# A change to a kernel

A Trainium2 kernel in Tile. Each change is traced through the code before it is run; then its result is given, and at the end why.

## The inputs

From the reference program:

~~~python
D_MODEL = 1024
BATCH = 1
SEQ = 2048
DEPTH = 1
GDN_HEADS = 8
GDN_HEAD_DIM = 128
GDN_WIDTH = GDN_HEADS * GDN_HEAD_DIM
GDN_CONV = 4
CHUNK = 64
CONV_WIDTH = 1024
SHORT_CONV = 3
MIX_WIDTH = GDN_WIDTH + CONV_WIDTH
EPS = 1e-6
PROJ_SPLITS = (
    3 * GDN_WIDTH,
    GDN_WIDTH,
    GDN_HEADS,
    GDN_HEADS,
    CONV_WIDTH,
    CONV_WIDTH,
    CONV_WIDTH,
    CONV_WIDTH,
)
PROJ_WIDTH = sum(PROJ_SPLITS)
kernel_name = "hybrid_gdn_shortconv_block"
_drawn_inputs = setup_inputs
def setup_inputs(seed: int = 0) -> dict:
    key = jax.random.key(seed)
    ks = jax.random.split(key, 12)
    f32 = jnp.float32
    x = jax.random.normal(ks[0], (BATCH, SEQ, D_MODEL), f32)
    norm_in_w = 1.0 + 0.02 * jax.random.normal(ks[1], (DEPTH, D_MODEL), f32)
    w_in = jax.random.normal(ks[2], (DEPTH, D_MODEL, PROJ_WIDTH), f32) * D_MODEL ** -0.5
    conv_qkv_w = jax.random.normal(ks[3], (DEPTH, GDN_CONV, 3 * GDN_WIDTH), f32) * GDN_CONV ** -0.5
    A_log = jnp.log(jax.random.uniform(ks[4], (DEPTH, GDN_HEADS), f32, minval=1.0, maxval=16.0))
    dt = jnp.exp(jax.random.uniform(ks[5], (DEPTH, GDN_HEADS), f32,
                                    minval=math.log(1e-3), maxval=math.log(1e-1)))
    dt_bias = dt + jnp.log(-jnp.expm1(-dt))
    gdn_norm_w = 1.0 + 0.02 * jax.random.normal(ks[6], (DEPTH, GDN_HEAD_DIM), f32)
    conv_w = jax.random.normal(ks[7], (DEPTH, SHORT_CONV, CONV_WIDTH), f32) * SHORT_CONV ** -0.5
    conv_b = 0.01 * jax.random.normal(ks[8], (DEPTH, CONV_WIDTH), f32)
    w_out = jax.random.normal(ks[9], (DEPTH, MIX_WIDTH, D_MODEL), f32) * MIX_WIDTH ** -0.5
    final_norm_w = 1.0 + 0.02 * jax.random.normal(ks[10], (D_MODEL,), f32)
    return {"x": x, "norm_in_w": norm_in_w, "w_in": w_in, "conv_qkv_w": conv_qkv_w,
            "A_log": A_log, "dt_bias": dt_bias, "gdn_norm_w": gdn_norm_w,
            "conv_w": conv_w, "conv_b": conv_b, "w_out": w_out,
            "final_norm_w": final_norm_w}
def setup_inputs(seed=0):
    import zlib
    import numpy as np
    out = dict(_drawn_inputs(seed))
    spreads = {}
    factors = {'norm_in_w': 2.811, 'gdn_norm_w': 7.763, 'conv_b': 8.0, 'final_norm_w': 2.923}
    for name, (base, spread) in spreads.items():
        noise = np.random.default_rng([zlib.crc32(name.encode()), seed]).standard_normal(out[name].shape)
        drawn = base * np.exp(spread * noise) if base else spread * noise
        out[name] = jnp.asarray(drawn.astype(out[name].dtype))
    for name, factor in factors.items():
        out[name] = (out[name] * factor).astype(out[name].dtype)
    return out
~~~

## The kernel

This version passes the check below. Parts that the changes do not touch are left out, as marked.

~~~python
import math
from contextlib import ExitStack
import concourse.bass as bass
import concourse.tile as tile
from concourse import mybir
from concourse.masks import make_identity
from concourse._compat import with_exitstack
F32 = mybir.dt.float32
F32R = mybir.dt.float32r
F16 = mybir.dt.float16
BF16 = mybir.dt.bfloat16
I32 = mybir.dt.int32
AF = mybir.ActivationFunctionType
ALU = mybir.AluOpType
AX = mybir.AxisListType
P = 128
EPS = 1e-6
NT4 = 6
PSUM = bass.MemoryType.PSUM
# ... lines 20 to 28 stand in the diff
def is_ap(x):
    return hasattr(x, "tensor") and hasattr(x, "ap")
class Clock:
    def __init__(self):
        self.t = dict.fromkeys(ORDER, 0.0)
        self.dma = {"SP": 0.0, "ACT": 0.0}
        self.wr, self.rd, self.last = {}, {}, {}
        self.func = None
        self.n = 0
        self.rows = {}
    def box(self, ap):
        ten = ap.tensor
        name = ten.name
        row = self.rows.get(name)
        if row is None:
            row = 0
            if ap.space != DRAM:
                row = 1
                for n in list(ten.shape)[1:]:
                    row *= n
            self.rows[name] = row
        pat = list(ap.ap)
        off = ap.offset
        if row:
            p0, f0 = divmod(off, row)
            p1 = p0 + pat[0][1]
            pat = pat[1:]
        else:
            p0, p1, f0 = 0, 1, off
        f1 = f0 + 1
        for step, n in pat:
            f1 += abs(step) * (n - 1)
        return name, p0, p1, f0, f1
    @staticmethod
    def run_of(ap):
        run, rest = 1, list(ap.ap)
        if ap.space != DRAM:
            rest = rest[1:]
        for step, n in reversed(rest):
            if step == run:
# ... lines 69 to 79 left out
    def parts(self, a, k):
# ... lines 81 to 86 left out
        for key, v in k.items():
            if key == "accum_out":
# ... lines 89 to 105 left out
    def cost(self, eng, op, outs, ins, a, k):
# ... lines 107 to 122 left out
        if eng == "ACT":
# ... lines 124 to 127 left out
            if "accum_out" in k:
# ... lines 129 to 150 left out
    def emit(self, eng, op, a, k):
# ... lines 152 to 156 left out
        if op == "dma_start":
# ... lines 158 to 164 left out
            self.dma[eng] = max(self.dma[eng], start + 1.5) + n * size / (RATE[eng] * run / (run + 700)) + 0.1
# ... lines 166 to 203 left out
def hybrid_layer_kernel(ctx, tc, x, norm_in_w, w_in, conv_qkv_w, A_log, dt_bias, gdn_norm_w,
# ... lines 205 to 207 left out
    PE, ACT, DVE, POOL, SP = (Engine(clk, r, k) for r, k in zip(
        (nc.tensor, nc.scalar, nc.vector, nc.gpsimd, nc.sync), ORDER))
    T, D = x.shape[-2], x.shape[-1]
    H = A_log.shape[-1]
    G = conv_b.shape[-1] // P
    KD = D // P
    KT = KD // 2
# ... lines 215 to 217 left out
    CB = BLK // P
    KM = H + G
# ... lines 220 to 222 left out
    assert BLK == 512 and KT == 4 and T == 2 * HALF
# ... lines 224 to 231 left out
    colc = colb + G * P
    colh = colc + G * P
    colzc = colh + G * P
# ... lines 235 to 244 left out
    dram = ctx.enter_context(tc.tile_pool(name="dram", bufs=1, space=DRAM))
# ... lines 246 to 256 left out
    def spawn(gen, prio=2):
        seq[0] += 1
        tasks.append([prio, seq[0], 0.0, gen])
        tasks.sort(key=lambda t: (t[0], t[1]))
    def mark(*key):
        done.add(key)
        marks[0] += 1
    def step(t):
        before = clk.n, marks[0]
# ... lines 266 to 280 left out
    def idle(until=None):
# ... lines 282 to 284 left out
        if not wakes:
            raise RuntimeError(f"nothing left to wait for at {now()}: "
# ... lines 287 to 293 left out
    def need(*keys):
        while not all(k in done for k in keys):
            yield None
    def wait_for(*keys):
        stall(lambda: all(k in done for k in keys))
    def do(fn, *a, back=BACK, lead=None, **k):
        e = fn.eng
        lead = LEAD[e] if lead is None else lead
        while True:
            t = clk.ready(e, a, k)
            cur, q = now(), clk.t[e]
            late = t > (cur if lead < 0 else max(cur, q)) + lead
            if not late and q <= cur + back:
                break
            yield max(t - max(lead, 0.0) if late else 0.0, q - back, cur + 0.1)
        fn(*a, **k)
# ... lines 310 to 331 left out
            where[tag] = clk.last.get(name, 0.0)
            slots[kind].append(tag)
        marks[0] += 1
    def t4(name):
        tag = earliest("t4")
        t_ = tp.tile([P, HALF + 3], F32, tag=tag, name=name)
        where[t_.tensor.name] = "t4", tag
        return t_
    def room(n=1):
        while len(slots["t4"]) < n:
            yield None
    free4 = rel
    def either(n=512):
        return POOL if max(now(), clk.t["POOL"]) + 0.2 + 0.0026 * n <= \
            max(now(), clk.t["DVE"]) + 1.0 + 0.001 * n else DVE
    mixd = dram.tile([T // P, P, KM, P], F32, name="mixd")
    zd = dram.tile([2 * H, P, HALF], F32, name="zd")
    NR = 4
    QW = BLK // NR
    x1d = dram.tile([7, P, KT, NR, 2, QW], F16, name="x1d")
    x0d = dram.tile([7, P, KT, NR, 2, QW], F16, name="x0d")
    wod = [dram.tile([P, 2, D], F16, name=f"wod{k}") for k in range(KM)]
    once = hd.tile([P, NC, P], F32, tag="vp", name="once")
    rows_a, rows_b, mid = once[:, 0, :], once[:, 1, :], once[:, 2, :]
    xt0 = []
    for n in range(2 * CB):
        x2 = hd.tile([P, NC * P], F32, tag=("kq", "NA")[n // CB] + str(n // 2 % 2), name="x2", bufs=2)
        xt0.append(x2[:, 0:D])
    nexpA = const([P, H], "nexpA")
    dtb = const([P, H], "dtb")
    n1, n2, n3 = 4 * 3 * H, 3 * G, G
    for i in range(CB):
        SP.dma_start(xt0[i], xf[i * P:(i + 1) * P, :])
        if i == 0:
            SP.dma_start(rows_b[0:KD, :], norm_in_w[0].rearrange("(t c) -> t c", c=P))
            SP.dma_start(rows_b[KD:KD + 1, :], gdn_norm_w)
    plan, pairs = [], []
    def pair(kind, half, i):
        c = {"kq": (colk, colq), "vz": (colv, colz), "ca": (colc, colh), "cb": (colb, colzc)}[kind]
# ... lines 371 to 380 stand in the diff
            order.append((half, h))
            pair("kq", half, h)
            if grp == 0 and i == 0:
                plan.append(("gates", half, 0, None))
            n, m = PLAN[qt][i]
            for c in convs[:n]:
                pair(*c)
            pair("vz", half, h)
            for c in convs[n:n + m]:
                pair(*c)
            convs = convs[n + m:]
        QOF += [qt] * (len(pairs) - n0)
        for p in range(n0, len(pairs)):
            if half == 0:
                WID.append(len(prep))
                prep.append(p)
            else:
                WID.append(WID[pairs.index((0,) + pairs[p][1:])])
    NP = len(prep)
    NA_ = QOF.count(0)
    last_of = [len(QOF) - 1 - QOF[::-1].index(qt) for qt in range(4)]
    raws, ops = {}, {}
    cred.update(raw=2, rawb=2, G1=1, G2=1, G3=1, G4=1, G7=1)
    wsc = const([P, NP, 5], "wsc")
    WG = 2 * KT * P
    wcd = [dram.tile([P, 7 * WG], F16, name=f"wc{n}") for n in range(NP)]
    junk_sq = const([P, D], "junk_sq", BF16)
    def rtag(w):
        return "rawb" if w < NA_ and w % 2 else "raw"
    def fetch_one(p, j):
        raw = wst.tile([P, KD, P], F32, tag=rtag(p), name="raw", bufs=2)
        col = pairs[prep[p]][3][j]
        raws[p, j] = raw
        return raw, w_in_v[:, :, col:col + P]
    cred["raw"] -= 2
    for j in (1, 0):
        SP.dma_start(*fetch_one(0, j))
    mark("raw", 0)
    def fetcher():
        for p in range(1, NP):
            for j in (1, 0):
                yield from hold(rtag(p))
                raw, src = fetch_one(p, j)
                yield from do(SP.dma_start, raw, src)
# ... lines 425 to 434 left out
    after = const([P, P], "after")
# ... lines 436 to 461 left out
        yield from do(DVE.tensor_scalar, o, r, gain, None, op0=ALU.mult)
# ... lines 463 to 475 left out
        yield from do(DVE.tensor_reduce, m1, m, axis=AX.X, op=ALU.max)
# ... lines 477 to 506 left out
        DVE.tensor_copy(fold[:, a * 32:(a + 1) * 32], fold[:, 0:32])
    S_all = const([P, H, P], "S_all")
    Wt = [const([P, NC, P], f"Wt{i}") for i in range(1)]
    for w in Wt:
        POOL.memset(w, 0.0)
    Vt = const([P, NC, 64], "Vt")
    POOL.memset(Vt, 0.0)
    halo = const([P, 3 * H, 3], "halo")
    halo_c = const([P, G, 2], "halo_c")
    X11, X21, XT2, X22, XT1, XT4, XT3 = range(7)
    xop = [hp.tile([P, KT, NR, 2, QW], F16, tag=f"X{o}", name="xop") for o in range(7)]
    def split16(dst, src):
        src = src.rearrange("p (r w) -> p r w", r=NR)
        yield from do(ACT.activation, dst[:, :, 0], src, AF.Copy)
        yield from do(either().tensor_tensor, dst[:, :, 1], src, dst[:, :, 0], op=ALU.subtract)
    def norm_tile(xx, junk):
        ss = sm.tile([P, 1], F32, tag="s2", name="s2", bufs=4)
        yield from do(ACT.activation, junk, xx, AF.Square, accum_out=ss)
        yield from do(DVE.tensor_scalar, ss, ss, 1.0 / D, EPS, op0=ALU.mult, op1=ALU.add)
        rs = sm.tile([P, 1], F32, tag="rs", name="rs", bufs=4)
        yield from do(POOL.tensor_tensor, rs, ss, nhalf_pow[:, 0:1], op=ALU.pow)
        yield from do(DVE.tensor_scalar, xx, xx, rs, None, op0=ALU.mult)
    def sx_of(kt):
        return cols_x[:, kt:kt + 1]
    def first_x():
        junk = hd.tile([P, 2, D], BF16, tag="nb", name="junk")
        for i in range(CB):
            now_all(norm_tile(xt0[i], junk[:, i % 2]))
        for i in range(CB, 2 * CB):
            SP.dma_start(xt0[i], xf[i * P:(i + 1) * P, :])
        load_rows()
        keep = [t4("xf") for _ in range(4)]
        kept = lambda k: keep[k // 2][:, (k % 2) * BLK:(k % 2 + 1) * BLK]
        def trans(pt, k, b):
            for i in range(CB):
                yield from do(PE.transpose, pt[:, i * P:(i + 1) * P],
                              xt0[b * CB + i][:, k * P:(k + 1) * P], ident)
        def block0():
            for k in range(KD):
                pt = yield from acq("t")
# ... lines 547 to 552 stand in the diff
        def block1():
            for i in range(CB, 2 * CB):
                yield from norm_tile(xt0[i], junk[:, i % 2])
            for kt in range(KT):
                a = hd.tile([P, 2, BLK], F32, tag="E", name="xa", bufs=2)
                c = [hd.tile([P, BLK], F32, tag="kst", name="xc", bufs=4) for _ in range(2)]
                f11, f21, f22, t1, t2, t3 = kept(kt), kept(kt + KT), a[:, 0], a[:, 1], c[0], c[1]
                pt = yield from acq("t")
# ... lines 561 to 566 stand in the diff
                              op0=ALU.mult, op1=ALU.subtract)
                yield from do(DVE.scalar_tensor_tensor, t3, pt, sx_of(kt), f22,
                              op0=ALU.mult, op1=ALU.subtract)
                rel(pt)
                yield from do(either().tensor_tensor, t2, f22, t1, op=ALU.subtract)
                for o, f in ((XT2, t2), (X22, f22), (XT1, t1)):
                    yield from split16(xop[o][:, kt], f)
                    mark("x", 0, o, kt)
                yield from do(either().tensor_tensor, f21, f21, t2, op=ALU.subtract)
                for o, f in ((XT4, f21), (XT3, t3)):
                    yield from split16(xop[o][:, kt], f)
                    mark("x", 0, o, kt)
            for x_ in keep:
                free4(x_)
            mark("x0")
        spawn(block0(), 0)
        spawn(block1(), 1)
    def later_x():
        yield from need(("x0",), ("rows",))
        xs = [hd.tile([P, NC * P], F32, tag="kq1", name="x2", bufs=2) for _ in range(2)]
        ovs = []
        for _ in range(2):
            o16 = hd.tile([P, NC * P], F32, tag="NA1", name="o16", bufs=2)
            ovs.append(o16.bitcast(F16)[:, 0:14 * QW].rearrange("p (o s w) -> p o s w", o=7, s=2))
        for r in range(NR):
            for j in range(2):
                t0 = HALF + j * BLK + r * QW
                yield from do(SP.dma_start, xs[j], xf[t0:t0 + P, :], lead=0.0)
            for j in range(2):
                yield from norm_tile(xs[j], junk_sq)
            for kt in range(KT):
                a = hd.tile([P, 4, QW], F32, tag="osq", name="xa")
                c = hd.tile([P, 3, QW], F32, tag="on", name="xc")
                ov = ovs[kt % 2]
                f11, f21, f22, t1, t2, t3, t4_ = [a[:, i] for i in range(4)] + [c[:, i] for i in range(3)]
                pt = yield from acq("t")
                for n, (kk, j) in enumerate(((kt, 0), (kt + KT, 0), (kt + KT, 1), (kt, 1))):
                    yield from do(PE.transpose, pt[:, n * P:(n + 1) * P], xs[j][:, kk * P:(kk + 1) * P], ident)
                yield from do(ACT.activation, f11, pt[:, 0:P], AF.Copy, scale=sx_of(kt))
                yield from do(ACT.activation, a[:, 1:3].rearrange("p a b -> p (a b)"), pt[:, P:3 * P],
                              AF.Copy, scale=sx_of(kt + KT))
                yield from do(DVE.scalar_tensor_tensor, t1, pt[:, 3 * P:], sx_of(kt), f11,
                              op0=ALU.mult, op1=ALU.subtract)
                yield from do(DVE.scalar_tensor_tensor, t3, pt[:, 3 * P:], sx_of(kt), f22,
                              op0=ALU.mult, op1=ALU.subtract)
                rel(pt)
                yield from do(ACT.activation, ov[:, 0:4, 0], a, AF.Copy)
                yield from do(either(QW).tensor_tensor, t2, f22, t1, op=ALU.subtract)
                yield from do(either().tensor_tensor, ov[:, 0:4, 1], a, ov[:, 0:4, 0], op=ALU.subtract)
                yield from do(either(QW).tensor_tensor, t4_, f21, t2, op=ALU.subtract)
                yield from do(ACT.activation, ov[:, 4:7, 0], c, AF.Copy)
                yield from do(either(3 * QW).tensor_tensor, ov[:, 4:7, 1], c, ov[:, 4:7, 0], op=ALU.subtract)
                yield from do(SP.dma_start, x1d[:, :, kt, r].rearrange("o p s w -> p o (s w)"),
                              ov.rearrange("p o s w -> p o (s w)"), lead=-1.0)
        mark("x1d")
    STORED = (X11, X21, X22, XT1, XT2, XT3, XT4)
    def store_x():
        for i, o in enumerate(PRODUCTS):
            yield from need(("x0",), (8 + i, 0))
            yield from do(ACT.dma_start, x0d[o].rearrange("p k r s w -> p (k r s w)"),
                          xop[o].rearrange("p k r s w -> p (k r s w)"))
        mark("x0d")
    def reload_x():
        yield from need(("x0d",))
        for qt in range(1, 4):
            for o in PRODUCTS:
                yield from need(("free", qt - 1, o))
# ... lines 634 to 640 stand in the diff
    def hold(kind):
        while cred[kind] == 0:
            yield None
        cred[kind] -= 1
    held = {}
    def scales():
        for p in range(NP):
            if p >= NA_:
                yield from need(("go", p))
            yield from need(("raw", p))
            s2, inv1, rho = (wsc[:, p, j:j + 1] for j in (1, 2, 4))
# ... lines 652 to 661 stand in the diff
            yield from do(DVE.tensor_scalar, rho, s2, inv1, None, op0=ALU.mult)
            yield from do(DVE.tensor_scalar, wsc[:, p, 2:4], wsc[:, p, 2:4], isx, None, op0=ALU.mult)
            mark("s", p)
    def parts_of(p):
        r1, r2 = raws[p, 0], raws[p, 1]
        return r1[:, 0:KT], r1[:, KT:KD], r2[:, 0:KT], r2[:, KT:KD]
    def gtag(w, tag):
        if w < NA_:
            return tag
        return {"G1": "G1", "G2": "G2", "G7": "G4", "G3": "G1", "G4": "G2"}[tag]
    def prepare_hi():
        for p in range(NP):
            yield from need(("s", p))
            s1, s2 = wsc[:, p, 0:1], wsc[:, p, 1:2]
            for tag, dep, nk in (("G1", "s", KD), ("G2", "st", KT), ("G7", "st", KT), ("G3", "st", KD), ("G4", "a12", KT)):
                yield from need((dep, p))
                yield from hold(gtag(p, tag))
                g = wst.tile([P, 2, nk, P], F16, tag=gtag(p, tag), name="g", bufs=1)
                src = {"G1": lambda: raws[p, 0], "G2": lambda: held[p][:, 0], "G7": lambda: held[p][:, 1],
                       "G3": lambda: raws[p, 1], "G4": lambda: parts_of(p)[1]}[tag]()
                yield from do(ACT.activation, g[:, 0], src, AF.Copy, scale=s2 if tag == "G3" else s1)
                held[p, tag] = g, src
                mark("h", p, tag)
    def prepare_lo():
        def keep(g, at, p, tag):
# ... lines 687 to 693 stand in the diff
        def low(p, tag, js, at):
            yield from need(("h", p, tag))
            g, src = held.pop((p, tag))
            s = wsc[:, p, 1:2] if tag == "G3" else wsc[:, p, 0:1]
            yield from do(DVE.scalar_tensor_tensor, g[:, 1], src, s, g[:, 0], op0=ALU.mult, op1=ALU.subtract)
            if p < NA_:
                for o, j in enumerate(js):
                    ops[p, j] = lambda k, s, o=o: g[:, s, o * KT + k, :]
                    mark("w", p, j)
            spawn(keep(g, at, p, tag), 2)
        for p in range(NP):
            yield from need(("s", p))
            rho = wsc[:, p, 4:5]
            A11, A12, A21, A22 = parts_of(p)
            st = wst.tile([P, 2, KT, P], F32, tag="st", name="st")
            held[p] = st
            yield from low(p, "G1", (0, 1), 0)
            yield from do(DVE.scalar_tensor_tensor, st[:, 1], A21, rho, A11, op0=ALU.mult, op1=ALU.subtract)
            yield from do(either().tensor_tensor, A21, A21, A22, op=ALU.add)
            yield from do(DVE.scalar_tensor_tensor, st[:, 0], A21, rho, A11, op0=ALU.mult, op1=ALU.subtract)
            mark("st", p)
            yield from do(either().tensor_tensor, A12, A12, st[:, 0], op=ALU.subtract)
            mark("a12", p)
            yield from low(p, "G2", (2,), 2)
            yield from low(p, "G7", (3,), 3)
            yield from low(p, "G3", (4, 5), 4)
            rel(rtag(p))
            yield from low(p, "G4", (6,), 6)
            rel(rtag(p))
            del raws[p, 0], raws[p, 1], held[p]
            if p == NA_ - 1:
                mark("first")
        mark("prepared")
    BIG = [("rawb", 2), ("rawb", 2), ("G3", 1)]
    SMALL = ["G7"]
    def reload_w():
        yield from need(("first",))
        nb = ns = 0
        for p in range(NA_, len(pairs)):
            src = wcd[WID[p]]
            for js, at, n in (((0, 1), 0, 2), ((2, 3), 2, 2), ((4, 5), 4, 2), ((6,), 6, 1)):
                for tag in {0: ("G1",), 2: ("G2", "G7"), 4: ("G3",), 6: ("G4",)}[at]:
# ... lines 736 to 743 left out
                g = wst.tile([P, n * WG], F16, tag=tag, name="gr", bufs=bufs)
                yield from do(SP.dma_start, g, src[:, at * WG:(at + n) * WG])
                if js == (2, 3):
                    v = g.rearrange("p (o s k c) -> p o s k c", o=2, s=2, k=KT)
                    for o, j in enumerate(js):
                        ops[p, j] = lambda k, s, v=v, o=o: v[:, o, s, k, :]
                else:
                    v = g.rearrange("p (s k c) -> p s k c", s=2, c=P)
                    for o, j in enumerate(js):
                        ops[p, j] = lambda k, s, v=v, o=o: v[:, s, o * KT + k, :]
# ... lines 754 to 767 left out
    def product(ps, p, half, j, start, stop=True):
# ... lines 769 to 772 left out
        for kt in range(KT):
            wait_for(("x", QOF[p], o, kt))
            for a, b in ((0, 0), (0, 1), (1, 0)):
                mm(psv, w(kt, a), xop[o][:, kt, :, b], start=start and kt == 0 and a + b == 0,
                   stop=stop and kt == KT - 1 and a == 1,
# ... lines 778 to 782 left out
    def quad(p, last_use):
        half = pairs[p][0]
# ... lines 785 to 811 left out
        spawn(chain(y, d), 0)
        spawn(sums(d), 0)
        for j in range(7):
# ... lines 815 to 830 left out
            else:
                for jj, g in ((1, "G1"), (2, "G2"), (3, "G7"), (5, "G3"), (6, "G4")):
                    if j == jj:
                        spawn(give(p, g), 0)
# ... lines 835 to 845 left out
    def gate_weights():
        raw = wst.tile([P, KD, 2 * H], F32, tag="wgr", name="wgr")
        yield from do(SP.dma_start, raw, w_in_v[:, :, colba:colba + 2 * H])
        ss = sm.tile([P, 2], F32, tag="wss", name="wss")
        pt = yield from acq("t")
        yield from do(ACT.activation, pt[:, 0:KD * 2 * H], raw.rearrange("p k c -> p (k c)"), AF.Square,
                      accum_out=ss[:, 0:1])
        yield from do(PE.matmul, pt[:, 0:1], ones, ss[:, 0:1], start=True, stop=True)
# ... lines 854 to 861 left out
    def gates(half):
# ... lines 863 to 865 left out
        for b in range(2):
            kind = "d"
            ps = take(kind)
            todo = [(X11, 0), (X21, KT)] if b == 0 else [(X11, 0), (XT1, 0), (X22, KT)]
            mms = [(o, k0, kt, s) for o, k0 in todo for kt in range(KT) for s in range(2)]
            for n, (o, k0, kt, s) in enumerate(mms):
                wait_for(("x", half, o, kt))
                mm(ps[0:4 * H, :].rearrange("p (r w) -> p r w", r=NR), wg[:, k0 + kt, :], xop[o][:, kt, :, s], start=n == 0, stop=n == len(mms) - 1)
            def evac(ps=ps, b=b):
# ... lines 875 to 877 left out
                if b:
                    spawn(gates_post(half, rows), 0)
            spawn(evac(), 0)
# ... lines 881 to 905 left out
        yield from do(ACT.activation, e, ab, AF.Exp, scale=-1.0)
        yield from do(DVE.tensor_scalar, ab, e, 2.0, None, op0=ALU.add)
        yield from do(DVE.reciprocal, ab, ab)
        s = small("s")
        yield from do(DVE.tensor_tensor, s, e, ab, op=ALU.mult)
        z = small("e")
        yield from do(DVE.tensor_tensor, z, s, s, op=ALU.mult)
# ... lines 913 to 917 left out
        yield from do(DVE.scalar_tensor_tensor, p, s, 2.0, p, op0=ALU.mult, op1=ALU.mult)
        yield from do(DVE.scalar_tensor_tensor, p, y, 0.0, p, op0=ALU.max, op1=ALU.add)
        g = small("s")
        yield from do(DVE.tensor_tensor, g, p, nexpA.unsqueeze(2).to_broadcast([P, H, NC]), op=ALU.mult)
        yield from do(DVE.tensor_scalar, beta, beta, 1.0, None, op0=ALU.add)
# ... lines 923 to 970 left out
    def conv_k(half, h, c1, c2, p, st):
        idx = order.index((half, h))
        st["kq"] = {}
        def make(b):
# ... lines 975 to 982 left out
            st["kq"][b] = hd.tile([P, CB, 2, P], F32, tag="kq" + side(idx), name="kq", bufs=2)
            mark("kqt", half, h, b)
            return st["kq"][b][:, :, 0, :], ("k", half, h, b)
        yield from taps(half, H + h, c1, [lambda: make(0), lambda: make(1)], p, 0, ("c1", p))
    def conv_q(half, h, c2, p, st):
        def make(b):
            yield from need(("kqt", half, h, b))
            return st["kq"][b][:, :, 1, :], ("q", half, h, b)
# ... lines 991 to 1001 left out
        yield from do(ACT.activation, z, z, AF.Silu, scale=sc_of(p, 3))
# ... lines 1003 to 1005 left out
    def sumsq(acc, src):
        yield from do(ACT.activation, junk_sq[:, 0:P], src, AF.Square, accum_out=acc)
    def gdn(half, h, st):
# ... lines 1009 to 1016 left out
        yield from do(SP.dma_start, E, gd[0, h:h + 1].to_broadcast([P, NC, P]), lead=0.0)
        yield from do(POOL.affine_select, out=E, in_=E, pattern=[[0, NC], [1, P]], compare_op=ALU.is_ge,
                      fill=-1e30, base=0, channel_multiplier=-1)
# ... lines 1020 to 1022 left out
        kqs = st["kq"]
# ... lines 1024 to 1028 left out
        ksts, NAs = {}, {}
        def kq(c):
            return kqs[c // CB][:, c % CB]
        def NA(c):
            return NAs[c // CB][:, c % CB]
        def decayed(c0, pq):
            for i in range(2):
                c = c0 + i
                yield from do(DVE.scalar_tensor_tensor, NA(c),
# ... lines 1038 to 1044 left out
        for b in range(2):
# ... lines 1046 to 1048 left out
            kst = ksts[b] = hd.tile([P, CB, P], F32, tag="kst", name="kst", bufs=4)
            sl = slice(b * CB, (b + 1) * CB)
            pk = yield from acq("t")
            for i in range(CB):
                yield from do(PE.transpose, pk[:, i * P:(i + 1) * P], kq(b * CB + i)[:, 0, :], ident)
# ... lines 1054 to 1064 left out
            NAs[b] = hd.tile([P, CB, 2, P], F32, tag="NA" + side(idx), name="NA", bufs=2)
            for c0 in range(b * CB, b * CB + CB, 2):
                pq = yield from acq("t")
                for i in range(2):
                    c = c0 + i
                    yield from do(PE.matmul, pq[:, i * 256:(i + 1) * 256], kq(c)[:, 0, :],
                                  kq(c).rearrange("p a i -> p (a i)"), start=True, stop=True)
                yield from decayed(c0, pq)
            for a in range(4):
                r0 = a * 32
                yield from do(SP.dma_start, nd[a, sl].rearrange("c r x -> r c x"),
                              NAs[b][r0:r0 + 32, :, 0, r0:r0 + 32], lead=0.0)
# ... lines 1077 to 1081 left out
        for a in range(4):
            yield from do(SP.dma_start, nb[a * npart:(a + 1) * npart].rearrange("p r x -> p (r x)"),
                          nd.rearrange("a c r x -> (a c) (r x)"), lead=0.0)
        mark("nbr", idx)
        W = Wt[0]
        spawn(invert(nb, W, idx), 1)
        sq = hd.tile([P, NC, P], F32, tag="E", name="sq", bufs=2)
        for b in range(2):
            sl = slice(b * CB, (b + 1) * CB)
            yield from do(DVE.transpose, sq[:, sl], kqs[b][:, :, 1, :])
            yield from do(ACT.activation, sq[:, sl], sq[:, sl], AF.Square)
# ... lines 1093 to 1095 left out
        yield from do(SP.dma_start, qe, gd[1, h:h + 1].to_broadcast([P, NC, P]), lead=0.0)
# ... lines 1097 to 1117 left out
        for a, q0 in ((0, 0), (2, 0), (1, 32)):
            r0 = a * 32
            yield from do(DVE.transpose, V[r0:r0 + 32, :, q0:q0 + 32], W[r0:r0 + 32, :, r0:r0 + 32])
        Q = hd.tile([P, NC, 64], F32, tag="Q", name="Q")
        N1 = NC * 32
        for a in (0, 2):
            p0, p1 = a * 32, a * 32 + 32
            pq = yield from acq("t")
            for c in range(NC):
                yield from do(PE.matmul, pq[p1:p1 + 32, c * 32:(c + 1) * 32], NA(c)[p0:p0 + 32, 0, p1:p1 + 32],
# ... lines 1128 to 1130 left out
            rel(pq)
        for a in (0, 2):
            p0, p1 = a * 32, a * 32 + 32
            pq = yield from acq("t")
            for c in range(NC):
                yield from do(PE.matmul, pq[p0:p0 + 32, c * 32:(c + 1) * 32], Q[p1:p1 + 32, c, 0:32],
                              W[p1:p1 + 32, c, p1:p1 + 32], start=True, stop=True)
                if a == 0:
                    yield from do(PE.matmul, pq[p1:p1 + 32, c * 32:(c + 1) * 32], W[p1:p1 + 32, c, p1:p1 + 32],
                                  Q[p1:p1 + 32, c, 0:32], start=True, stop=True)
            yield from do(ACT.activation, W[p0:p0 + 32, :, p1:p1 + 32],
                          pq[p0:p0 + 32, 0:N1].rearrange("p (c i) -> p c i", i=32), AF.Copy)
            if a == 0:
                yield from do(ACT.activation, V[p1:p1 + 32, :, 0:32],
                              pq[p1:p1 + 32, 0:N1].rearrange("p (c i) -> p c i", i=32), AF.Copy)
            rel(pq)
        pq = yield from acq("t")
        for c in range(NC):
            yield from do(PE.matmul, pq[64:128, c * 64:(c + 1) * 64], NA(c)[0:64, 0, 64:128], V[0:64, c, :],
                          start=True, stop=True)
        yield from do(ACT.activation, Q[64:128], pq[64:128, 0:NC * 64].rearrange("p (c i) -> p c i", i=64), AF.Copy)
        rel(pq)
        pq = yield from acq("t")
        for c in range(NC):
            yield from do(PE.matmul, pq[0:64, c * 64:(c + 1) * 64], Q[64:128, c, :], W[64:128, c, 64:128],
                          start=True, stop=True)
        yield from do(ACT.activation, W[0:64, :, 64:128], pq[0:64, 0:NC * 64].rearrange("p (c i) -> p c i", i=64),
                      AF.Copy)
        rel(pq)
        S = S_all[:, h, :]
        for b in range(2):
            po = yield from acq("o")
            po = po.rearrange("p (c i) -> p c i", i=P)
            for i in range(CB):
                c = b * CB + i
                first = half == 0 and c == 0
                pr = yield from acq("r")
                pa, pu, pe = pr[:, 0:P], pr[:, P:2 * P], pr[:, 2 * P:3 * P]
                r = sm.tile([P, P], F32, tag="r", name="r")
# ... lines 1170 to 1189 stand in the diff
    def gdn_post(half, h, b, po, qss):
        idx = order.index((half, h))
        nq = CB * 4
        sl = slice(b * nq, (b + 1) * nq)
        if idx or b:
            yield from need(("post", idx if b else idx - 1, 1 - b))
        pov = po.rearrange("p c i -> p (c i)")
        oc = hd.tile([P, BLK], F32, tag="oc", name="oc")
        yield from do(ACT.activation, oc, pov, AF.Copy, back=9.0)
        rel(po)
        if idx == 0:
            yield from need(("x1d",))
        ocv = oc.rearrange("p (a i) -> p a i", i=32)
        osq = hd.tile([P, nq, 32], F32, tag="osq", name="osq")
        on = hd.tile([P, nq, 32], F32, tag="on", name="on")
        yield from do(ACT.activation, osq, ocv, AF.Square)
        yield from do(DVE.transpose, on, osq)
        op = sm.tile([P, nq], F32, tag="op", name="op")
        yield from do(DVE.tensor_reduce, op, on, axis=AX.X, op=ALU.add)
        yield from do(DVE.scalar_tensor_tensor, op, qss[:, sl], EPS * P * P, op, op0=ALU.mult, op1=ALU.add)
        pt = yield from acq("t")
        yield from do(PE.matmul, pt[:, 0:nq], fold, op, start=True, stop=True)
        oss = sm.tile([P, nq], F32, tag="oss", name="oss")
        yield from do(DVE.tensor_scalar, oss, pt[:, 0:nq], 1.0 / P, EPS * EPS * P, op0=ALU.mult, op1=ALU.add)
        rel(pt)
        yield from do(POOL.tensor_tensor, oss, oss, nhalf_pow[:, 0:1].to_broadcast([P, nq]), op=ALU.pow)
        yield from need(("z", half, h))
        zb = hd.tile([P, BLK], F32, tag="on", name="zb")
        yield from do(SP.dma_start, zb, zd[idx][:, b * BLK:(b + 1) * BLK])
        yield from do(DVE.transpose, osq, oss.unsqueeze(2).to_broadcast([P, nq, 32]))
        yield from do(either().tensor_tensor, ocv, ocv, osq, op=ALU.mult)
        yield from do(DVE.scalar_tensor_tensor, zb, oc, gnw, zb, op0=ALU.mult, op1=ALU.mult)
        t0 = half * NC + b * CB
        yield from do(SP.dma_start, mixd[t0:t0 + CB, :, h, :].rearrange("t p i -> p t i"),
                      zb.rearrange("p (t i) -> p t i", i=P))
        mark("post", idx, b)
    def invert(nb, W, idx):
        npart = 4 * NC
        X = hd.tile([P, 8, 32], F32, tag="nbx", name="nbx")
# ... lines 1229 to 1240 left out
        for a in range(4):
            yield from do(SP.dma_start, wd.rearrange("a c (r g) x -> g (a c) r x", g=4)[a],
                          X[a * npart:(a + 1) * npart], lead=0.0)
        if idx:
            yield from need(("rec", idx - 1, 1))
        for a in range(4):
            r0 = a * 32
            yield from do(SP.dma_start, W[r0:r0 + 32, :, r0:r0 + 32], wd[a].rearrange("c r x -> r c x"), lead=0.0)
        mark("w", idx)
    cst = {}
    def conv_a(half, g, c1, c2, p):
        yield from need(("c1", p), ("c2", p), ("rows",))
        w = sm.tile([P, 4], F32, tag="wq", name="wc", bufs=6)
        yield from do(DVE.tensor_scalar, w[:, 0:3], cols_a[:, n1 + g:n1 + n2:G], sc_of(p, 2), sc_of(p, 3),
# ... lines 1255 to 1280 left out
        yield from do(ACT.activation, zc, zc, AF.Silu, scale=sc_of(p, 3))
        yield from do(either(HALF).tensor_tensor, y, y, zc, op=ALU.mult)
# ... lines 1283 to 1293 left out
    def prep_wo():
        yield from need(("prepared",))
        yield from hold("G1")
        ss = sm.tile([P, KM], F32, tag="wos", name="wos", bufs=1)
        for k in range(KM):
            r = wst.tile([P, D], F32, tag="raw", name="wor", bufs=2)
            yield from do(SP.dma_start, r, w_out_v[:, k, :])
            yield from do(ACT.activation, junk_sq, r, AF.Square, accum_out=ss[:, k:k + 1])
        s1 = sm.tile([P, 1], F32, tag="m1", name="wo1", bufs=1)
        yield from do(DVE.tensor_reduce, s1, ss, axis=AX.X, op=ALU.add)
# ... lines 1304 to 1332 left out
    def load_mix():
        yield from need(*[("mixc", 0, g) for g in range(G)],
                        *[("post", order.index((0, H - 1)), b) for b in range(2)])
        for t in range(NT):
            if t == NC:
                yield from need(*[("post", 2 * H - 1, b) for b in range(2)], *[("mixc", 1, g) for g in range(G)])
# ... lines 1339 to 1348 left out
    def split_mix():
        for t in range(NT):
            yield from need(("mr", t, 0))
            ss = sm.tile([P, 2], F32, tag="mss", name="mss")
            for h in range(2):
                yield from need(("mr", t, h))
                yield from do(ACT.activation, junk_sq, mraw[t, h], AF.Square, accum_out=ss[:, h:h + 1])
            pt = yield from acq("t")
            yield from do(PE.matmul, pt[:, 0:2], ones_b, ss.bitcast(BF16)[:, 1::2], start=True, stop=True)
# ... lines 1358 to 1367 left out
            for h in range(2):
                m = hd.tile([P, 2, KM // 2 * P], F16, tag=("kq", "NA")[t % 2] + "10"[t // 2 % 2], name="mm", bufs=2)
# ... lines 1370 to 1377 left out
    def load_res():
        yield from need(("quads",))
        for t in range(NT):
            yield from need(("mix", t % 2, 1))
            if t >= 4:
                yield from need(("outd", t - 4))
            res[t] = wst.tile([P, D], F32, tag=("raw", "rawb")[t % 2], name="res", bufs=2)
            yield from do(SP.dma_start, res[t], xf[t * P:(t + 1) * P, :])
            mark("res", t)
    def finish(t, n, ps):
        yield from need(("res", t))
        xx = res[t][:, n * NW:(n + 1) * NW]
        yield from do(DVE.scalar_tensor_tensor, xx, ps, msc[:, t, 1:2], xx, op0=ALU.mult, op1=ALU.add, back=9.0)
        rel(ps)
        yield from do(ACT.activation, junk_sq[:, 0:NW], xx, AF.Square, accum_out=stat[:, n, t:t + 1])
        if n < NN - 1:
            return
        ss = stat[:, 0, t:t + 1]
        for m in range(1, NN):
            yield from do(DVE.tensor_tensor, ss, ss, stat[:, m, t:t + 1], op=ALU.add)
        yield from do(DVE.tensor_scalar, ss, ss, 1.0 / D, EPS, op0=ALU.mult, op1=ALU.add)
        yield from do(POOL.tensor_tensor, ss, ss, nhalf_pow[:, 0:1], op=ALU.pow)
        yield from need(("fnw",))
        for m in range(NN):
            c = slice(m * NW, (m + 1) * NW)
            yield from do(DVE.scalar_tensor_tensor, res[t][:, c], res[t][:, c], ss, fnw[0][:, c],
                          op0=ALU.mult, op1=ALU.mult)
            yield from do(SP.dma_start, outf[t * P:(t + 1) * P, c], res[t][:, c])
        mark("outd", t)
    fnw = [None]
    def load_fnw():
        yield from need(("quads",))
        fnw[0] = wst.tile([P, D], F32, tag="G3", name="fnw", bufs=1)
        yield from do(SP.dma_start, fnw[0], final_norm_w.rearrange("(a d) -> a d", a=1).to_broadcast([P, D]))
        mark("fnw")
    spawn(fetcher(), 0)
    first_x()
    spawn(scales(), 0)
    spawn(prepare_hi(), 1)
# ... lines 1417 to 1423 stand in the diff
    spawn(prep_wo(), 2)
    spawn(load_wo(), 1)
    spawn(load_mix(), 1)
    spawn(split_mix(), 1)
    sts = {}
    for n, (kind, half, i, p) in enumerate(plan):
        if kind == "gates":
            gates(half)
            continue
        end = p == len(pairs) - 1
        last = p in last_of
        for w in range(NA_, NP):
            if p >= NA_ and w - NA_ <= 1 + PACE * (p - NA_):
                mark("go", w)
        stall(lambda: len(slots["t4"]) >= (3 if kind == "vz" else 2))
        acc = t4("vacc")[:, 0:HALF] if kind == "vz" else None
        if kind == "kq":
            st = sts[half, i] = {}
            spawn(gdn(half, i, st), 1)
        c1, c2 = quad(p, last)
        if kind == "kq":
            spawn(conv_k(half, i, c1, c2, p, st), 1)
            spawn(conv_q(half, i, c2, p, st), 1)
        elif kind == "vz":
            spawn(conv_v(half, i, c1, acc, p, sts[half, i]), 2)
            spawn(gate_z(half, i, c2, p), 2)
        elif kind == "ca":
            spawn(conv_a(half, i, c1, c2, p), 3)
        elif kind == "cb":
            spawn(conv_b_(half, i, c1, c2, p), 3)
    mark("quads")
    spawn(load_res(), 1)
    spawn(load_fnw(), 2)
    def mm_out(t, k, ps, ns):
        wait_for(("wo", k), ("mix", t, k // (KM // 2)))
        m = mixs[t, k // (KM // 2)]
        kk = k % (KM // 2)
        for a, b in ((0, 0), (0, 1), (1, 0)):
            for n in ns:
# ... lines 1463 to 1465 left out
    for ts in groups:
# ... lines 1467 to 1471 left out
        for n in range(NN):
            for t in ts:
# ... lines 1474 to 1476 left out
                spawn(finish(t, n, pss[t][n]), 0)
# ... lines 1478 to 1514 left out
~~~

## The check

Each version is built for the chip and then run in the instruction-level simulator with its race detector on. The run must end, and the outputs must be finite and agree with the reference within bounds. A version can fail by a data race, a semaphore race, a deadlock, NaN or inf, wrong values, a read of memory that it has not written, or a refusal by the build. The simulator fills memory that was never written with NaN and refuses most reads of bytes that still belong to an earlier tile. Tile gives a tile its slot at its first write; tiles of one tag take their slots in the order in which the code first writes them, while other ready work may be reordered; a deadlock over slots is found when the kernel is built.

## Change 1, to the kernel above

~~~diff
--- before.py
+++ after.py
@@ -20,9 +20,13 @@
 DRAM = bass.MemoryType.DRAM
 BACK = 1.2
 DRAIN, SEM = 0.2, 0.06
-SAFE = -4.0
-RATE = {"SP": 330e3, "ACT": 200e3}
-PLAN = (((4, 0), (2, 0), (1, 0), (1, 0)), ((2, 0),) * 4, ((2, 0),) * 4, ((1, 0), (1, 0), (1, 1), (0, 4)))
+SAFE = -6.0
+XL = -4.0
+RL = -0.4
+RATE = {"SP": 330e3, "ACT": 250e3}
+GA = 5
+PLAN = (((4, 0), (3, 0), (2, 0), (1, 0)), ((2, 0), (3, 0), (2, 0), (3, 0)),
+        ((1, 0), (2, 0), (1, 0), (2, 0)), ((0, 0), (1, 0), (1, 0), (0, 4)))
 PACE = 0.8
 LEAD = {"PE": -0.4, "ACT": 0.0, "DVE": 0.0, "POOL": 0.0, "SP": -2.0}
 ORDER = ("PE", "ACT", "DVE", "POOL", "SP")
@@ -371,10 +375,10 @@
         plan.append((kind, half, i, len(pairs)))
         pairs.append((half, kind, i, (c[0] + i * P, c[1] + i * P)))
     order, QOF, WID, prep = [], [], [], []
-    HH, GG = H // 2, G // 2
+    HH = H // 2
     for qt in range(4):
         grp, half = divmod(qt, 2)
-        convs = [(f, half, grp * GG + g) for g in range(GG) for f in ("ca", "cb")]
+        convs = [(f, half, g) for g in (range(GA, G) if grp else range(GA)) for f in ("ca", "cb")]
         n0 = len(pairs)
         for i in range(HH):
             h = grp * HH + i
@@ -547,6 +551,7 @@
                 yield from trans(pt, k, 0)
                 o = xop[X11 if k < KT else X21]
                 yield from do(ACT.activation, kept(k), pt, AF.Copy, scale=sx_of(k))
+                mark("xk", k)
                 rel(pt)
                 yield from split16(o[:, k % KT], kept(k))
                 mark("x", 0, X11 if k < KT else X21, k % KT)
@@ -561,6 +566,7 @@
                 yield from trans(pt, kt + KT, 1)
                 yield from do(ACT.activation, f22, pt, AF.Copy, scale=sx_of(kt + KT))
                 rel(pt)
+                yield from need(("xk", kt), ("xk", kt + KT))
                 pt = yield from acq("t")
                 yield from trans(pt, kt, 1)
                 yield from do(DVE.scalar_tensor_tensor, t1, pt, sx_of(kt), f11,
@@ -634,7 +640,7 @@
                 src = x1d[STORED.index(o)] if qt % 2 else x0d[o]
                 xop[o] = hp.tile([P, KT, NR, 2, QW], F16, tag=f"X{o}", name="xop")
                 yield from do(ACT.dma_start, xop[o].rearrange("p k r s w -> p (k r s w)"),
-                              src.rearrange("p k r s w -> p (k r s w)"))
+                              src.rearrange("p k r s w -> p (k r s w)"), lead=XL)
                 for kt in range(KT):
                     mark("x", qt, o, kt)
     PRODUCTS = (X11, X21, XT2, XT3, XT1, XT4, X22)
@@ -652,10 +658,10 @@
             ss = sm.tile([P, 2], F32, tag="wss", name="wss")
             for j in range(2):
                 yield from do(ACT.activation, junk_sq, raws[p, j].rearrange("p k c -> p (k c)"),
-                              AF.Square, accum_out=ss[:, j:j + 1], lead=SAFE if p else None)
+                              AF.Square, accum_out=ss[:, j:j + 1], lead=SAFE if p > 1 else None)
             pt = yield from acq("t")
             yield from do(PE.matmul, pt[:, 0:2], ones_b, ss.bitcast(BF16)[:, 1::2], start=True, stop=True,
-                          lead=-3.0 if p else None)
+                          lead=-3.0 if p > 1 else None)
             yield from pow2_below(wsc[:, p, 0:2], pt[:, 0:2], 8192.0)
             rel(pt)
             yield from do(DVE.reciprocal, wsc[:, p, 2:4], wsc[:, p, 0:2])
@@ -687,7 +693,7 @@
             n = 1
             for d in g.shape[1:]:
                 n *= d
-            yield from do((ACT if p < NA_ else SP).dma_start, wcd[p][:, at * WG:at * WG + n], g.rearrange("p s k c -> p (s k c)"))
+            yield from do(SP.dma_start, wcd[p][:, at * WG:at * WG + n], g.rearrange("p s k c -> p (s k c)"))
             mark("kept", p, tag)
             if p >= NA_:
                 rel(gtag(p, tag))
@@ -1170,20 +1176,20 @@
                 if first:
                     yield from do(DVE.tensor_scalar, r, vp[:, c, :], -1.0, None, op0=ALU.mult, back=9.0)
                 else:
-                    yield from do(PE.matmul, pa, kq(c)[:, 0, :], S, start=True, stop=True)
+                    yield from do(PE.matmul, pa, kq(c)[:, 0, :], S, start=True, stop=True, lead=RL)
                     yield from do(DVE.scalar_tensor_tensor, r, pa, dec[:, 0, h, c:c + 1], vp[:, c, :],
                                   op0=ALU.mult, op1=ALU.subtract, back=9.0)
-                    yield from do(PE.matmul, po[:, i, :], S, kq(c)[:, 1, :], start=True, stop=False)
-                yield from do(PE.matmul, pu, W[:, c, :], r, start=True, stop=True)
+                    yield from do(PE.matmul, po[:, i, :], S, kq(c)[:, 1, :], start=True, stop=False, lead=RL)
+                yield from do(PE.matmul, pu, W[:, c, :], r, start=True, stop=True, lead=RL)
                 u = sm.tile([P, P], F32, tag="u", name="u")
                 yield from do(ACT.activation, u, pu, AF.Copy, back=9.0)
-                yield from do(PE.matmul, pe, ksts[b][:, i, :], u, start=True, stop=True)
+                yield from do(PE.matmul, pe, ksts[b][:, i, :], u, start=True, stop=True, lead=RL)
                 if first:
                     yield from do(DVE.tensor_copy, S, pe, back=9.0)
                 else:
                     yield from do(DVE.scalar_tensor_tensor, S, S, dec[:, 2, h, c:c + 1], pe,
                                   op0=ALU.mult, op1=ALU.add, back=9.0)
-                yield from do(PE.matmul, po[:, i, :], u, NA(c)[:, 1, :], start=first, stop=True)
+                yield from do(PE.matmul, po[:, i, :], u, NA(c)[:, 1, :], start=first, stop=True, lead=RL)
                 rel(pr)
             mark("rec", idx, b)
             spawn(gdn_post(half, h, b, po, qss), 1)
@@ -1417,7 +1423,7 @@
     spawn(prepare_lo(), 1)
     spawn(gate_weights(), 1)
     spawn(use_rows(), 1)
-    spawn(later_x(), 2)
+    spawn(later_x(), 1)
     spawn(reload_x(), 1)
     spawn(store_x(), 3)
     spawn(reload_w(), 1)
~~~

### Trace

**Step 1. The hunks.**
- Constants: `SAFE` -6.0, new `XL`, `RL`, `GA = 5`, `RATE["ACT"]`, a new `PLAN`. They touch emission order and the conv pair counts.
- `convs`: group 0 gets g = 0..4, group 1 gets g = 5..7; `GG` is removed. Touches `pairs`, `QOF`, `WID`, `NP`, `NA_`, `wsc`, `wcd`.
- `block0`: `mark("xk", k)` after the write of `kept(k)`; tag "t4" tiles `keep`.
- `block1`: `need(("xk", kt), ("xk", kt + KT))` before the second `acq("t")`.
- `reload_x`: `lead=XL` on the DMA into tags X0..X6.
- `scales`: `lead` applies only for `p > 1`.
- `keep`: the store into `wcd[p]` always issues from SP.
- `gdn`: `lead=RL` on five matmuls into `pa`, `pu`, `pe`, `po`.
- `later_x` priority 2 to 1; tags "kq1", "NA1", "osq", "on", and `x1d`.

**Step 2. PLAN counts.** G = 1024/128 = 8, HH = 4. Group 0 has 5×2 = 10 convs per half, group 1 has 3×2 = 6.
- qt 0: 4+3+2+1 = 10. qt 1: 2+3+2+3 = 10.
- qt 2: 1+2+1+2 = 6. qt 3: 0+1+1+(0+4) = 6.

Every list is used up exactly. In qt 0, i = 0 takes ca0, cb0, ca1, cb1; i = 1 takes ca2, cb2, ca3; i = 2 takes cb3, ca4; i = 3 takes cb4. A split between "ca" and "cb" across heads also occurs in the old row `(1, 0), (1, 0)`, and the list order keeps each "ca" ahead of its "cb". Pairs per quarter are 18, 18, 14, 14, total 64, equal to the old 4×16. `NA_` = 18, `NP` = 18+14 = 32, so `wsc` and `wcd` keep their sizes. `last_of` = [17, 35, 49, 63]. Does `pairs.index((0,) + pairs[p][1:])` find its match? qt 1 and qt 3 use the same g ranges and heads as qt 0 and qt 2, so each lookup succeeds. No printed line uses `GG` after its removal.

**Step 3. "go" marks.** For p ≥ 18 the loop marks w when `w - 18 <= 1 + 0.8*(p - 18)`. At p = 18: w = 18, 19. At p = 25: 6.6, w ≤ 24. At p = 33: 1+12 = 13, or just under it in floating point; p = 34 gives 13.8, which covers w = 31. The first use of w = 18 is pair p = 36. All "go" marks precede their use.

**Step 4. `rtag` and credits.** `rtag(w)` gives "rawb" for odd w < 18. Pair 17 takes "rawb" twice, pair 18 onward takes "raw". Each pair holds two and `prepare_lo` calls `rel(rtag(p))` twice, independent of `NA_`. `reload_w` reuses "rawb", "G3" and "G7" only after `need(("first",))`, marked at `p == NA_ - 1` = 17, following both releases. `gtag` switches at the same `NA_`. The guard lines inside `reload_w` (736 to 743) are left out.

**Step 5. The "xk" marks.** `block1` reads `f11 = kept(kt)` in the `t1` instruction and `f21 = kept(kt + KT)` later. `block0` writes `kept(k)` for k = 0..7 and marks at once. kt = 0 needs k = 0, 4; kt = 3 needs k = 3, 7. All are marked. Can the wait form a cycle? `block1` has executed `rel(pt)` before the `need`, so it holds no "t" slot while `block0` calls `acq("t")`. A second question: `f21` is overwritten in place by `do(either().tensor_tensor, f21, f21, t2, ...)`, while "xk" is marked before `split16(o[:, k % KT], kept(k))` has read it. For kt = 0, after the mark of k = 4, `block0` has two instructions to emit (ACT copy, subtract). `block1` must first emit four transposes, three elementwise operations and three `split16` calls, each with its own ACT copy and subtract, at priority 1 against priority 0. Its `do` calls obey the same `q <= cur + back` test on the same ACT queue. The overwrite is therefore emitted after the read, and Tile orders that write-after-read pair.

**Step 6. `lead` values.** With `lead < 0`, `late = t > cur + lead`: the instruction is held until the model time passes its ready time by |lead|. The yield value `max(t - 0, q - back, cur + 0.1)` always advances, so the loop ends. `RL` = -0.4 equals `LEAD["PE"]`, so the five `gdn` matmuls emit exactly as by default; their `start`/`stop` flags are unchanged. `XL` delays the `xop` reload; `mark("x", qt, o, kt)` still follows the DMA, and `product` calls `wait_for(("x", QOF[p], o, kt))`. In `scales`, p = 1 now emits earlier, still behind `need(("raw", p))`; the line that marks "raw" for p ≥ 1 is left out.

**Step 7. `keep` on SP.** `wcd[p]` and `g` are both F16, so no cast occurs. The Trainium skill, DMA: Bandwidth & Descriptors, states that plain copies may issue from SP or ACT, and that two DMAs on one queue are not ordered. The later read `src[:, at * WG:(at + n) * WG]` thus cannot rest on sharing SP; it rests on Tile's tracking of the DRAM pool tile `wcd[n]`, given emission after `mark("kept", p, tag)`. The loop over `("G1",)`, `("G2", "G7")` in `reload_w` has its body left out. Could the store block SP in a cycle? It waits on the DVE write of `g[:, 1]`, already emitted in `low` before `spawn(keep(...))`. The store's data dependencies point only to earlier-emitted instructions.

**Step 8. `later_x` at priority 1.** It starts behind `need(("x0",), ("rows",))`. Tag "kq1" has `bufs=2`: `xt0[2]`, `xt0[3]` hold it, with their last reads, the transposes of `block0`, emitted earlier; `xs` then takes both slots. Tag "NA1" held `xt0[6]`, `xt0[7]`, read before "x0". Earlier priority moves `later_x` further ahead of the next head that uses these tags; `side` and the guard in `make` are left out. Tags "osq" and "on" are closed by `if idx == 0: yield from need(("x1d",))`. `junk_sq` is shared with `scales`, written only by ACT under Tile's tracking. `x1d` is read in `reload_x` at qt 1 after `need(("free", 0, o))`, at the end of 18 pairs. No printed wait on "x1d" appears there, but `gdn_post` of idx 0 depends on it, and both a longer quarter 0 and the higher priority widen the margin.

**Step 9. Space and operands.** No tile shape or `bufs` changes, and no new operand meets an engine apart from the SP DMA of step 7.

**Step 10. Weighing.** No fault that is certain on every schedule was found. The index arithmetic closes exactly. The riskiest access is the read of `kept(kt)` and `kept(kt + KT)` in `block1` under the altered emission order, closed by `yield from need(("xk", kt), ("xk", kt + KT))`. Remaining possibilities are a slot deadlock over "t4" or "kq1"/"NA1" under the new plan, then an early read of `x1d`; both depend on left-out lines. The version is expected to pass.

Verdict before the run: it passes the check (chance of passing: 80 in 100).

### Result

The version passed the check. It also gave the right result on a Trainium2 chip.

## Why change 1 passed

A near version read memory that it had not written, or went out of bounds:

~~~text
RuntimeError: Attempt to read data for sbuf tensor xf_270 (id: 68) accessed memory that's uninitialized
~~~

From that version to this one:

~~~diff
--- before.py
+++ after.py
@@ -552,4 +552,5 @@
                 o = xop[X11 if k < KT else X21]
                 yield from do(ACT.activation, kept(k), pt, AF.Copy, scale=sx_of(k))
+                mark("xk", k)
                 rel(pt)
                 yield from split16(o[:, k % KT], kept(k))
@@ -566,4 +567,5 @@
                 yield from do(ACT.activation, f22, pt, AF.Copy, scale=sx_of(kt + KT))
                 rel(pt)
+                yield from need(("xk", kt), ("xk", kt + KT))
                 pt = yield from acq("t")
                 yield from trans(pt, kt, 1)
~~~

The weakest place is `block1` reading `keep`. `block0` and `block1` are separate tasks, interleaved in emission by the kernel's clock model. `block0` writes `kept(k)` in `do(ACT.activation, kept(k), pt, AF.Copy, scale=sx_of(k))`. `block1` reads `f11 = kept(kt)` in the `t1` instruction and `f21 = kept(kt + KT)` in `do(either().tensor_tensor, f21, f21, t2, op=ALU.subtract)`.

The rule comes from the code and the message: dependencies follow the order in which accesses are emitted, so a read emitted before its write is not ordered after that write and meets unwritten bytes.

The near version lacks the guard and stopped on `sbuf tensor xf_270`, "uninitialized". The tiles of `keep = [t4("xf") for _ in range(4)]` carry that name. The message does not name the reader, and nothing printed ties the number 270 to one of the four tiles; likely it is the read of `f21`, since k = 4..7 are written last.

The starting kernel had the same unguarded reads; among its printed lines only priority 0 against 1 and the modelled timing kept them behind the writes. No run shown tells which of the change's other hunks shifted the interleaving.

`mark("xk", k)` follows the emitted write, and `need(("xk", kt), ("xk", kt + KT))` holds both reads behind it for kt = 0..3, covering k = 0..7. It stands after `rel(pt)`, so `block1` holds no "t" slot while waiting.

The trace in hindsight. Steps 5 and 10 decided it: they named the reads of `kept(kt)` and `kept(kt + KT)` and the `need` that closes them, as the near version's message bears out.

Step 5's order between `split16` reading `kept(k)` and the overwrite of `f21` rested on priorities and instruction counts, with most of `step` left out; no printed line guards it. Steps 4, 6, 7 and 8 rested on left-out lines: the guards in `reload_w`, the "raw" mark, `side`, `make`.

The result settles, for this build, the doubts over slot deadlock on "t4", "kq1" and "NA1", the early read of `x1d`, and that overwrite.

To carry over. When a change retunes leads, rates or priorities in a kernel that interleaves generator tasks at build time, list each tile that one task writes and another reads, and find the `mark`/`need` pair that puts the write first in emission. Task priority alone is not such a guard.
